# A change to a kernel

A Trainium2 kernel in raw Bass for eight cores. Each change is traced through the code before it is run; then its result is given, and at the end why.

## The inputs

From the reference program:

~~~python
D_MODEL = 1024
BATCH = 8
SEQ = 2048
DEPTH = 1
PLE_DIM = 256
D_FF = 2816
CONV_CH = 512
CONV_K = 3
SSM_WIDTH = 512
SSM_GROUP = 16
SSM_GROUPS = SSM_WIDTH // SSM_GROUP
SSM_STATE = 64
ALPHA = (2.0 * DEPTH) ** 0.25
BETA = (8.0 * DEPTH) ** -0.25
LN_EPS = 1e-5
IN_COLS = 3 * CONV_CH + SSM_WIDTH + 2 * D_MODEL
def setup_inputs(seed: int = 0) -> dict:
    key = jax.random.key(seed)
    ks = jax.random.split(key, 40)
    f32 = jnp.float32
    nrm = lambda k, shape, s: (jax.random.normal(k, shape, f32) * s)
    L = DEPTH
    def gain(k):
        return 1.0 + nrm(k, (L, D_MODEL), 0.01)
    def bias(k, n=D_MODEL):
        return nrm(k, (L, n), 0.01)
    n_idx = jnp.arange(SSM_STATE, dtype=f32)
    lam_re = -0.5 + nrm(ks[20], (L, SSM_GROUPS, SSM_STATE), 0.01)
    lam_im = math.pi * n_idx[None, None, :] + nrm(ks[21], (L, SSM_GROUPS, SSM_STATE), 0.01)
    log_step = jax.random.uniform(ks[22], (L, SSM_GROUPS), f32,
                                  math.log(0.001), math.log(0.1))
    return {
        "x": jax.random.normal(ks[0], (BATCH, SEQ, D_MODEL), f32),
        "p": jax.random.normal(ks[1], (DEPTH, BATCH, SEQ, PLE_DIM), f32),
        "ffn1_w_in": nrm(ks[2], (L, D_MODEL, 2 * D_FF), D_MODEL ** -0.5),
        "ffn1_w_out": nrm(ks[3], (L, D_FF, D_MODEL), BETA * D_FF ** -0.5),
        "ln1_g": gain(ks[4]),
        "ln1_b": bias(ks[5]),
        "mix_w_in": nrm(ks[6], (L, D_MODEL, IN_COLS), D_MODEL ** -0.5),
        "conv_w": nrm(ks[7], (L, CONV_K, CONV_CH), CONV_K ** -0.5),
        "conv_b": bias(ks[8], CONV_CH),
        "conv_w_out": nrm(ks[9], (L, CONV_CH, D_MODEL), BETA * CONV_CH ** -0.5),
        "ssm_lam_re": lam_re,
        "ssm_lam_im": lam_im,
        "ssm_log_step": log_step,
        "ssm_b_re": nrm(ks[23], (L, SSM_GROUPS, SSM_STATE, SSM_GROUP), (2.0 * SSM_GROUP) ** -0.5),
        "ssm_b_im": nrm(ks[24], (L, SSM_GROUPS, SSM_STATE, SSM_GROUP), (2.0 * SSM_GROUP) ** -0.5),
        "ssm_c_re": nrm(ks[25], (L, SSM_GROUPS, SSM_GROUP, SSM_STATE), (2.0 * SSM_STATE) ** -0.5),
        "ssm_c_im": nrm(ks[26], (L, SSM_GROUPS, SSM_GROUP, SSM_STATE), (2.0 * SSM_STATE) ** -0.5),
        "ssm_d": nrm(ks[27], (L, SSM_GROUPS, SSM_GROUP), 1.0),
        "ssm_w_glu": nrm(ks[28], (L, SSM_WIDTH, 2 * D_MODEL), BETA * SSM_WIDTH ** -0.5),
        "mix_w_out": nrm(ks[29], (L, D_MODEL, D_MODEL), BETA * D_MODEL ** -0.5),
        "ln2_g": gain(ks[10]),
        "ln2_b": bias(ks[11]),
        "ffn2_w_in": nrm(ks[12], (L, D_MODEL, 2 * D_FF), D_MODEL ** -0.5),
        "ffn2_w_out": nrm(ks[13], (L, D_FF, D_MODEL), BETA * D_FF ** -0.5),
        "ln3_g": gain(ks[14]),
        "ln3_b": bias(ks[15]),
        "ple_w_in": nrm(ks[16], (L, PLE_DIM, D_MODEL), BETA * PLE_DIM ** -0.5),
        "ple_w_gate": nrm(ks[17], (L, D_MODEL, D_MODEL), D_MODEL ** -0.5),
        "ln4_g": gain(ks[18]),
        "ln4_b": bias(ks[19]),
    }
~~~

## The kernel

This version passes the check below. Parts that the changes do not touch are left out, as marked.

~~~python
import math
from contextlib import ExitStack
import numpy as np
import concourse.bass as bass
import concourse.mybir as mybir
from concourse.bass_utils import run_bass_kernel_spmd
F32 = mybir.dt.float32
BF16 = mybir.dt.bfloat16
U8 = mybir.dt.uint8
AF = mybir.ActivationFunctionType
ALU = mybir.AluOpType
D = 1024
SEQ = 2048
DFF = 2816
NF = DFF // 128
NJ = NF // 2
PLE = 256
ALPHA = 2.0 ** 0.25
EPS = 1e-5
NCORES = 8
HOOK_J = 6
WCH = [(0, 6), (6, 12), (12, 17), (17, 22)]
KB = 1024
def chunk_of(k):
    return [i for i, (a, b) in enumerate(WCH) if a <= k < b][0]
def psum_order():
    out = []
    for m in range(2):
        for st in range(2):
            for j in range(NJ):
                for f in (2 * j, 2 * j + 1):
                    out += [("f", m, st, f, th) for th in range(2)]
                if m == 0 and st == 0 and j == HOOK_J:
                    out += [("pt", bk) for bk in range(8)]
                    out += [("tp", bk) for bk in range(8)]
            for s in range(9):
                if s < 8:
                    out.append(("o", m, st, s))
                if s > 0:
                    out += [("t", m, 1 + 2 * st, s - 1, kb) for kb in range(2)]
            if st == 0:
                out += [("cc", m, ct, th) for ct in range(4) for th in range(2)]
                out += [("su", m, s) for s in range(8)]
                out += [("cb", m, ct, th) for ct in range(4) for th in range(2)]
                out += [("ut", m, q) for q in range(8)]
                out += [("e", m, q) for q in range(8)]
                out += [("y", m, q) for q in range(8)]
                out += [("st", m, q) for q in range(4)]
                for ft in range(8):
                    for th in range(2):
                        out += [("mg", m, ft, th, i) for i in range(3)]
                for s in range(10):
                    if s < 8:
                        out.append(("mo", m, s))
                    if s > 1:
                        out += [("t", m, 2, s - 2, kb) for kb in range(2)]
        out += [("pl", m, s, hf) for s in range(8) for hf in range(2)]
    return out
PSN = {k: i for i, k in enumerate(psum_order())}
def weight_order():
    out = []
    for m in range(2):
        for st in range(2):
            out += [("f", m, st, j) for j in range(NJ)]
            if st == 0:
                out += [("cc", m, 0), ("cc", m, 1), ("su", m), ("cb", m)] + [("mg", m, ft) for ft in range(8)]
        out += [("pg", m, hf) for hf in range(2)]
    return out
WKEYS = weight_order()
WN = {k: i for i, k in enumerate(WKEYS)}
def last_use_of_weights(key):
# ... lines 72 to 78 left out
        return ("cb", key[1], 3, 1)
    if key[0] == "mg":
        return ("mg", key[1], key[2], 1, 2)
    return ("pl", key[1], 7, key[2])
def tile_no(m, ln, s):
    return (m * 4 + ln) * 8 + s
def build_program():
    nc = bass.Bass("TRN2", target_bir_lowering=False)
    es = ExitStack()
    def din(name, shape):
        return nc.dram_tensor(name, list(shape), F32, kind="ExternalInput").ap()
# ... lines 90 to 107 left out
    out_d = nc.dram_tensor("out", [SEQ, D], F32, kind="ExternalOutput").ap()
    OFF = {}
# ... lines 110 to 114 left out
    arena = es.enter_context(nc.sbuf_tensor("arena", [128, cur], U8))
    def view(off, dtype, shape):
        n = 1
        for s in shape:
            n *= s
        a = arena[:, off:off + n * (4 if dtype == F32 else 2)].bitcast(dtype)
        if len(shape) == 1:
            return a
        names = " ".join("d%d" % i for i in range(len(shape)))
        kw = {"d%d" % i: shape[i] for i in range(len(shape) - 1)}
        return a.rearrange("p (%s) -> p %s" % (names, names), **kw)
    mo = OFF["MISC"]
    def misc(shape, dtype=F32):
        nonlocal mo
        n = 1
        for s in shape:
            n *= s
        v = view(mo, dtype, shape)
        mo = (mo + n * (4 if dtype == F32 else 2) + 63) // 64 * 64
        return v
    R1o, R2o = OFF["R1"], OFF["R2"]
    X = view(OFF["X"], F32, [8, 1024])
    XT = view(OFF["XT"], BF16, [8, 1024])
    GB = view(OFF["GB"], F32, [2, 1024])
    H = view(R1o, BF16, [NF, 1024])
    WOUT = view(R2o, BF16, [NF, 1024])
    WS = [view(OFF["R3"] + 8 * KB * i, BF16, [4096]) for i in range(3)]
    WS8 = [w.rearrange("p (k c) -> p k c", k=8) for w in WS]
    TOEP = view(OFF["S5C"], BF16, [32, 128])
    PT = view(OFF["S5C"] + 8 * KB, BF16, [32, 2, 64])
    QT = view(OFF["S5C"] + 16 * KB, BF16, [32, 128])
    IDF = misc([128])
    IDB = misc([128], BF16)
    MASK4 = misc([512])
    CW = misc([4, 4])
    VH = misc([4, 8])
    SC = misc([16, 2])
    A1 = misc([16, 2])
    A2 = misc([16, 2])
    DSK = misc([32])
    LNS = [misc([4]) for _ in range(2)]
    LNA = [misc([4]) for _ in range(2)]
    HALFPI = misc([1])
    SM = misc([22, 16])
    PW16 = misc([2, 16, 16])
    A1C = misc([16, 2])
    A2C = misc([16, 2])
    PWF = misc([2, 16, 8])
    PWR = misc([2, 16, 8])
    TMPA = [misc([512]) for _ in range(2)]
    EPS4 = misc([1])
    EPS1 = misc([1])
    assert mo <= OFF["MISC"] + 16000
    GBs = view(OFF["GB"], F32, [6, 16, 16])
    PN = view(OFF["X"], F32, [16, 2, 128])
    QN = view(OFF["X"] + 16 * KB, F32, [16, 2, 128])
    PPB = view(OFF["X"] + 16 * KB, BF16, [16, 2, 128])
    TA = view(R1o + 32 * KB, F32, [16, 128])
    PPS = view(R1o + 32 * KB, BF16, [32, 128])
    TMASK = view(R1o + 40 * KB, F32, [512])
    TB = view(OFF["S5C"], F32, [16, 128])
    QB = view(OFF["S5C"], BF16, [16, 2, 128])
# ... lines 177 to 179 left out
    EE_ = view(R1o, F32, [16, 2, 128])
    SSTK = view(R1o, BF16, [32, 128])
    MG = view(R1o, BF16, [8, 1024])
    VV = view(R1o + 16 * KB, F32, [4, 8, 129])
    SS = view(R1o + 16 * KB, F32, [16, 2, 129])
    MT = [view(R1o + 16 * KB + 2 * KB * i, F32, [512]) for i in range(6)]
    CBZ = view(R1o + 33 * KB, BF16, [4, 1024])
# ... lines 187 to 189 left out
    UT = view(R2o, BF16, [32, 128])
    ST_ = view(R2o, BF16, [4, 1024])
    SBF = view(R2o + 8 * KB, BF16, [16, 2, 128])
    CB = view(R2o + 8 * KB, F32, [16, 2, 9])
    ZZ = view(R2o, F32, [4, 1024])
    STM = view(R2o + 16 * KB, BF16, [8, 512])
    WMO = view(R2o + 28 * KB, BF16, [8, 1024])
    WPI = view(R1o + 24 * KB, BF16, [2, 1024])
    PTT = view(R1o + 8 * KB, BF16, [2, 1024])
    EEt = [view(R1o + 12 * KB + 2 * KB * i, F32, [512]) for i in range(4)]
    EEp = [view(R1o + 12 * KB + 4 * KB * i, F32, [1024]) for i in range(2)]
    JUNK = view(R1o + 20 * KB, BF16, [1024])
    PSALL = es.enter_context(nc.psum_tensor("psall", [128, 4096], F32))
    def bank(key, h=0):
        b = 2 * (PSN[key] % 4) + h
        return PSALL[:, 512 * b:512 * b + 512]
    def pair(key):
        b = 2 * (PSN[key] % 4)
        return PSALL[:, 512 * b:512 * b + 1024]
    def sem(name):
        return es.enter_context(nc.semaphore(name))
    s_full = sem("psum_full")
# ... lines 212 to 214 left out
    s_gb = sem("gb_loaded")
# ... lines 216 to 229 left out
    s_a = sem("act_steps")
    s_sq = sem("square_done")
    s_var = sem("variance_done")
    s_z4 = sem("ple_sum_done")
    s_xn = sem("normalized")
    s_gm = sem("gain_done")
    s_y = sem("ln_done")
    s_ptan = sem("pro_act")
    s_ptdv = sem("pro_dve")
    s_tm = sem("mixer_tmp")
    s_scan = sem("scan_steps")
    s_sbf = sem("sbf_done")
    s_silu = sem("silu_done")
    s_sig = sem("sigmoid_done")
    s_conv = sem("conv_done")
    s_z0 = sem("conv_first_term")
    def full(eng, key):
        eng.wait_ge(s_full, PSN[key] + 1)
    def free(ins, key):
        ins.then_inc(s_free[PSN[key] % 4], 1)
    def wait_freed(eng, key):
        eng.wait_ge(s_free[PSN[key] % 4], PSN[key] // 4 + 1)
# ... lines 252 to 291 left out
    def pool_program(pool):
# ... lines 293 to 298 left out
        def slot_of(key):
# ... lines 300 to 302 left out
            return n % 3
        def load(key, src):
            i = slot_of(key)
            n = 3584 if key[0] == "mg" else 4096
            pool.dma_start(out=WS[i][:, 0:n], in_=src).then_inc(s_ws[i], 16)
        def load_wout(st, ci):
            a, b = WCH[ci]
            pool.dma_start(out=WOUT[:, a:b, :], in_=wo_d[st][:, a:b, :]).then_inc(s_wo[ci], 16)
        def load_xt(m, th):
            pool.dma_start(out=XT[:, :, th * 512:(th + 1) * 512],
                           in_=xt_d[m, th].rearrange("p (k c) -> p k c", k=8)).then_inc(s_xt[th], 16)
        def ln_pool(m, ln, s):
            n = tile_no(m, ln, s)
            if s == 0:
                pool.wait_ge(s_gb, 32 * (n // 8 + 1))
            pool.wait_ge(s_xn, n + 1)
            pool.tensor_tensor(X[:, s, :], X[:, s, :], GB[:, 0, :], ALU.mult).then_inc(s_gm, 1)
            pool.wait_ge(s_gm, n + 1)
            pool.tensor_tensor(X[:, s, :], X[:, s, :], GB[:, 1, :], ALU.add).then_inc(s_y, 1)
        load_xt(0, 0)
        load(("f", 0, 0, 0), wi_d[0][0])
        load_xt(0, 1)
        for j in (1, 2):
            load(("f", 0, 0, j), wi_d[0][j])
        for m in range(2):
            for st in range(2):
# ... lines 329 to 337 left out
                if st == 0:
                    for q in range(2):
                        load(("cc", m, q), mcc_d[q])
                    load(("su", m), msu_d)
                    for s in range(8):
                        ln_pool(m, 0, s)
                    full(pool, ("o", m, 0, 7))
                    pool.dma_start(out=WMO, in_=mwo_d).then_inc(s_wmo, 16)
                    load(("cb", m), mcb_d)
                    for ft in range(8):
                        load(("mg", m, ft), mmg_d[ft])
                    for j in range(3):
                        load(("f", m, 1, j), wi_d[1][j])
                    for s in range(8):
                        ln_pool(m, 1, s)
            for hf in range(2):
                load(("pg", m, hf), pwg_d[hf])
            if m == 0:
                load(("f", 1, 0, 0), wi_d[0][0])
            for s in range(8):
                ln_pool(m, 2, s)
            full(pool, ("o", m, 1, 7))
            pool.dma_start(out=PTT.rearrange("p k c -> p (k c)"), in_=pt_d[m]).then_inc(s_p, 16)
            pool.dma_start(out=WPI.rearrange("p k c -> p (k c)"), in_=pwi_d).then_inc(s_wpi, 16)
            for s in range(8):
                ln_pool(m, 3, s)
                if m == 0 and s % 4 == 3:
                    full(pool, ("pl", 0, s, 1))
                    load_xt(1, s // 4)
            if m == 0:
                for j in (1, 2):
                    load(("f", 1, 0, j), wi_d[0][j])
    def pe_program(pe):
        order = iter(psum_order())
        def take(key):
            assert next(order) == key, key
            n = PSN[key]
            if n >= 4:
                pe.wait_ge(s_free[n % 4], n // 4)
        def weights(key):
            i = WN[key] % 3
            pe.wait_ge(s_ws[i], 16 * (WN[key] // 3 + 1))
            return i
        def transposes(m, ln, s):
            for kb in range(2):
                take(("t", m, ln, s, kb))
                for kk in range(4):
                    k = 4 * kb + kk
                    ins = pe.transpose(bank(("t", m, ln, s, kb))[:, kk * 128:(kk + 1) * 128],
                                       X[:, s, k * 128:(k + 1) * 128], IDF)
                ins.then_inc(s_full, 1)
        def ffn(m, st):
            for j in range(NJ):
                w = WS8[weights(("f", m, st, j))]
                for fl in range(2):
                    for th in range(2):
                        key = ("f", m, st, 2 * j + fl, th)
                        if j == 0 and fl == 0 and st == 0:
                            pe.wait_ge(s_xt[th], 16 * (m + 1))
                        if j == 0 and fl == 0 and st == 1:
                            wait_freed(pe, ("t", m, 2, 4 * th + 3, 1))
                            wait_freed(pe, ("t", m, 2, 4 * th + 3, 0))
                        take(key)
                        for h in range(2):
                            for k in range(8):
                                ins = pe.matmul(bank(key, h), lhsT=w[:, k, 256 * h + fl * 128:256 * h + fl * 128 + 128],
                                                rhs=XT[:, k, th * 512:(th + 1) * 512], start=k == 0, stop=k == 7)
                        ins.then_inc(s_full, 1)
                if m == 0 and st == 0 and j == HOOK_J:
                    prologue()
            for s in range(9):
                if s < 8:
                    key = ("o", m, st, s)
                    take(key)
                    for h in range(2):
                        for k in range(NF):
                            if s % 4 == 0 and h == 0:
                                wait_freed(pe, ("f", m, st, k, s // 4))
                            if s == 0 and h == 0 and k in (0, 6, 12, 17):
                                pe.wait_ge(s_wo[chunk_of(k)], 16 * (2 * m + st + 1))
                            ins = pe.matmul(bank(key, h), lhsT=H[:, k, s * 128:(s + 1) * 128],
                                            rhs=WOUT[:, k, h * 512:(h + 1) * 512], start=k == 0, stop=k == NF - 1)
                    ins.then_inc(s_full, 1)
                if s > 0:
                    pe.wait_ge(s_y, tile_no(m, 2 * st, s - 1) + 1)
                    transposes(m, 1 + 2 * st, s - 1)
        def prologue():
            pe.wait_ge(s_ptdv, 1)
            for bk in range(8):
                take(("pt", bk))
                for i in range(4):
                    gp, ri = 2 * bk + i // 2, i % 2
                    ins = pe.transpose(bank(("pt", bk))[:, i * 128:(i + 1) * 128], PN[:, gp, ri, :], IDF)
                ins.then_inc(s_full, 1)
            pe.wait_ge(s_qt, 64)
            pe.wait_ge(s_pps, 64)
            for bk in range(8):
                take(("tp", bk))
                for gl in range(4):
                    g = 4 * bk + gl
                    ins = pe.matmul(bank(("tp", bk))[:, gl * 128:(gl + 1) * 128], lhsT=PPS[:, g, :], rhs=QT[:, g, :],
                                    start=True, stop=True)
                ins.then_inc(s_full, 1)
        def mixer(m):
            for ct in range(4):
                if ct % 2 == 0:
                    w = WS8[weights(("cc", m, ct // 2))]
                for th in range(2):
                    key = ("cc", m, ct, th)
                    if ct == 0:
                        wait_freed(pe, ("t", m, 1, 4 * th + 3, 0))
                        wait_freed(pe, ("t", m, 1, 4 * th + 3, 1))
                    take(key)
                    for h in range(2):
                        c0 = 256 * h + (ct % 2) * 128
                        for k in range(8):
                            ins = pe.matmul(bank(key, h), lhsT=w[:, k, c0:c0 + 128],
                                            rhs=XT[:, k, th * 512:(th + 1) * 512], start=k == 0, stop=k == 7)
                    ins.then_inc(s_full, 1)
            w = WS8[weights(("su", m))]
            for s in range(8):
# ... lines 459 to 538 left out
            for s in range(10):
                if s < 8:
# ... lines 541 to 544 left out
                    for h in range(2):
                        for k in range(8):
                            ins = pe.matmul(bank(key, h), lhsT=MG[:, k, s * 128:(s + 1) * 128],
                                            rhs=WMO[:, k, h * 512:(h + 1) * 512], start=k == 0, stop=k == 7)
                    ins.then_inc(s_full, 1)
                if s > 1:
                    pe.wait_ge(s_y, tile_no(m, 1, s - 2) + 1)
                    transposes(m, 2, s - 2)
        def ple(m):
            sl = [weights(("pg", m, 0)), weights(("pg", m, 1))]
            pe.wait_ge(s_p, 16 * (m + 1))
            pe.wait_ge(s_wpi, 16 * (m + 1))
            for s in range(8):
                for kb in range(2):
                    wait_freed(pe, ("t", m, 3, s, kb))
                for hf in range(2):
                    key = ("pl", m, s, hf)
                    take(key)
                    for kt in range(2):
                        pe.matmul(bank(key, 0), lhsT=PTT[:, kt, s * 128:(s + 1) * 128],
                                  rhs=WPI[:, kt, hf * 512:(hf + 1) * 512], start=kt == 0, stop=kt == 1)
                    for k in range(8):
                        ins = pe.matmul(bank(key, 1), lhsT=XT[:, k, s * 128:(s + 1) * 128],
                                        rhs=WS8[sl[hf]][:, k, :], start=k == 0, stop=k == 7)
                    ins.then_inc(s_full, 1)
        pe.wait_ge(s_idf, 2)
        pe.wait_ge(s_const, 2)
        for m in range(2):
            ffn(m, 0)
            mixer(m)
            ffn(m, 1)
            ple(m)
    def act_program(act):
        na = 0
        def evac_t(m, ln, s):
            key = ("t", m, ln, s, 0)
            full(act, key)
            free(act.activation(out=XT[:, 0:4, s * 128:(s + 1) * 128],
                                in_=bank(key).rearrange("p (a b) -> p a b", a=4), func=AF.Copy), key)
        def ln(m, l, s, src_key, epsap, junk):
            nonlocal na
            n = tile_no(m, l, s)
            sl = s % 2
            if src_key is None:
                act.wait_ge(s_z4, 8 * m + s + 1)
            else:
                wait_freed(act, src_key)
            act.activation(out=junk, in_=X[:, s, :], func=AF.Square, accum_out=LNA[sl][:, 0:1]).then_inc(s_sq, 1)
            act.wait_ge(s_var, n + 1)
            act.activation(out=LNA[sl][:, 1:2], in_=LNS[sl][:, 3:4], func=AF.Ln, bias=epsap).then_inc(s_a, 1)
            na += 1
            act.wait_ge(s_a, na)
            act.activation(out=LNA[sl][:, 2:3], in_=LNA[sl][:, 1:2], func=AF.Exp, scale=-0.5).then_inc(s_a, 1)
            na += 1
            act.wait_ge(s_a, na)
            act.activation(out=LNA[sl][:, 3:4], in_=LNS[sl][:, 1:2], func=AF.Identity,
                           scale=LNA[sl][:, 2:3]).then_inc(s_a, 1)
            na += 1
            act.wait_ge(s_a, na)
            act.activation(out=X[:, s, :], in_=X[:, s, :], func=AF.Identity, bias=LNA[sl][:, 3:4],
                           scale=LNA[sl][:, 2:3]).then_inc(s_xn, 1)
        def prologue_pe_part():
            for bk in range(8):
                key = ("pt", bk)
                full(act, key)
                for gpl in range(2):
                    gp = 2 * bk + gpl
                    ins = act.activation(out=PT[:, 2 * gp:2 * gp + 2, :, :],
                                         in_=bank(key)[:, gpl * 256:(gpl + 1) * 256].rearrange(
                                             "p (ri par n) -> p par ri n", ri=2, par=2), func=AF.Copy)
                free(ins, key)
            act.wait_ge(s_ptdv, 2)
            act.activation(out=PPB[:, :, 0, :], in_=TA, func=AF.Copy).then_inc(s_ptan, 1)
            act.activation(out=PPB[:, :, 1, :], in_=PN[:, :, 1, :], func=AF.Copy).then_inc(s_ptan, 1)
        def ffn(m, st):
            for f in range(NF):
                for th in range(2):
                    u = 2 * f + th
                    if m == 0 and st == 0 and f == 2 * HOOK_J + 2 and th == 0:
                        prologue_pe_part()
                    if m == 0 and st == 0 and u == 1:
                        act.wait_ge(s_par, 16)
                        act.activation(out=DT, in_=LS, func=AF.Exp).then_inc(s_ptan, 1)
                    if m == 0 and st == 0 and u == 2:
                        act.wait_ge(s_v, 2)
                        act.activation(out=MAG, in_=AA, func=AF.Exp, scale=1.0 / 32)
                        act.activation(out=ZI, in_=TH, func=AF.Sin, scale=1.0 / 32)
                        act.activation(out=ZR, in_=TH, func=AF.Sin, scale=1.0 / 32,
                                       bias=HALFPI).then_inc(s_ptan, 2)
                    key = ("f", m, st, f, th)
                    full(act, key)
                    if u >= 2:
                        wait_freed(act, ("f", m, st, (u - 2) // 2, th))
                    act.activation(out=TMPA[u % 2], in_=bank(key, 0), func=AF.Silu).then_inc(s_silu, 1)
                    if m == 0 and st == 0 and u == 4 * HOOK_J + 3:
                        act.wait_ge(s_ptdv, 1)
                        act.activation(out=QB, in_=QN, func=AF.Copy).then_inc(s_ptan, 1)
            for s in range(8):
                if s == 0:
                    wait_freed(act, ("f", m, st, NF - 1, 1))
                    wait_freed(act, ("f", m, st, NF - 1, 0))
                ln(m, 2 * st, s, ("o", m, st, s), EPS4, TMPA[0].bitcast(BF16))
                if s > 0:
                    evac_t(m, 1 + 2 * st, s - 1)
            evac_t(m, 1 + 2 * st, 7)
        def mixer(m):
            for ct in range(4):
                for th in range(2):
# ... lines 653 to 655 left out
                    if u >= 2:
                        wait_freed(act, ("cc", m, (u - 2) // 2, th))
                    act.activation(out=TMPA[u % 2], in_=bank(key, 1), func=AF.Copy).then_inc(s_silu, 1)
            for s in range(0, 8, 2):
                key = ("su", m, s)
# ... lines 661 to 695 left out
            for ft in range(8):
                for th in range(2):
# ... lines 698 to 702 left out
                    full(act, k0)
                    act.activation(out=t1, in_=bank(k0, 0), func=AF.Sigmoid).then_inc(s_sig, 1)
                    free(act.activation(out=t2, in_=bank(k0, 1), func=AF.Sigmoid), k0)
                    full(act, k1)
                    act.activation(out=t3, in_=bank(k1, 0), func=AF.Sigmoid).then_inc(s_sig, 1)
            for s in range(8):
                ln(m, 1, s, ("mo", m, s), EPS1, TMPA[0].bitcast(BF16))
                if s > 1:
                    evac_t(m, 2, s - 2)
            evac_t(m, 2, 6)
            evac_t(m, 2, 7)
        def ple(m):
            for s in range(8):
                for hf in range(2):
                    u = 2 * s + hf
                    key = ("pl", m, s, hf)
                    full(act, key)
                    if u >= 2:
                        wait_freed(act, ("pl", m, (u - 2) // 2, hf))
                    act.activation(out=TMPA[u % 2], in_=bank(key, 1), func=AF.Sigmoid).then_inc(s_sig, 1)
                ln(m, 3, s, None, EPS1, JUNK)
        act.wait_ge(s_const, 2)
        for m in range(2):
            ffn(m, 0)
# ... lines 727 to 729 left out
    def dve_program(dve):
        nv = 0
        def chain(ins):
            nonlocal nv
            ins.then_inc(s_v, 1)
            nv += 1
            dve.wait_ge(s_v, nv)
        def tt(o, a, b, op):
            chain(dve.tensor_tensor(o, a, b, op))
        def ts(o, a, s1, s2, op0, op1=None):
            if s2 is None:
                chain(dve.tensor_scalar(o, a, s1, None, op0))
            else:
                chain(dve.tensor_scalar(o, a, s1, s2, op0, op1))
        def cp(o, a):
            chain(dve.tensor_copy(o, a))
        def evac_t(m, ln, s):
            key = ("t", m, ln, s, 1)
            full(dve, key)
            free(dve.tensor_copy(XT[:, 4:8, s * 128:(s + 1) * 128], bank(key).rearrange("p (a b) -> p a b", a=4)), key)
        def ln(m, l, s, src, src_key, scal):
            n = tile_no(m, l, s)
            sl = s % 2
            if n >= 2:
                dve.wait_ge(s_xn, n - 1)
            if l == 0:
                dve.wait_ge(s_x[s], 16 * (m + 1))
            if src_key is not None:
                full(dve, src_key)
            ins = dve.scalar_tensor_tensor(out=X[:, s, :], in0=X[:, s, :], scalar=scal, in1=src, op0=ALU.mult,
                                           op1=ALU.add, accum_out=LNS[sl][:, 0:1])
            if src_key is None:
                ins.then_inc(s_z4, 1)
                dve.wait_ge(s_z4, 8 * m + s + 1)
            else:
                free(ins, src_key)
                wait_freed(dve, src_key)
            ts(LNS[sl][:, 1:2], LNS[sl][:, 0:1], -1.0 / 1024, None, ALU.mult)
            tt(LNS[sl][:, 2:3], LNS[sl][:, 1:2], LNS[sl][:, 1:2], ALU.mult)
            dve.wait_ge(s_sq, n + 1)
            dve.scalar_tensor_tensor(out=LNS[sl][:, 3:4], in0=LNA[sl][:, 0:1], scalar=1.0 / 1024, in1=LNS[sl][:, 2:3],
                                     op0=ALU.mult, op1=ALU.subtract).then_inc(s_var, 1)
        def prologue():
            dve.wait_ge(s_ptan, 1)
            tt(AA, LR, DT, ALU.mult)
            tt(TH, LI, DT, ALU.mult)
# ... lines 776 to 854 left out
            def v4(ap):
                return ap.rearrange("p g (s j) -> p g s j", s=8)
            def pw_b(pw, ri):
                return pw[:, ri, :, :].unsqueeze(3).broadcast_to([128, 16, 8, 16])
            def bc_b(x):
                return x.unsqueeze(2).broadcast_to([128, 16, 8, 16])
# ... lines 861 to 879 left out
        def prologue_pe_part():
            dve.wait_ge(s_qt, 64)
            irb = IR.unsqueeze(2).broadcast_to([128, 16, 128])
            iib = II.unsqueeze(2).broadcast_to([128, 16, 128])
            Pr, Pi = PN[:, :, 0, :], PN[:, :, 1, :]
            full(dve, ("pt", 7))
            tt(TA, Pr, irb, ALU.mult)
            tt(TB, Pi, iib, ALU.mult)
            tt(TA, TA, TB, ALU.subtract)
            tt(TB, Pi, irb, ALU.mult)
            tt(Pr, Pr, iib, ALU.mult)
            dve.tensor_tensor(Pi, TB, Pr, ALU.add).then_inc(s_ptdv, 1)
            dve.wait_ge(s_ptdv, 2)
            for bk in range(8):
                key = ("tp", bk)
                full(dve, key)
                if bk > 0:
                    wait_freed(dve, ("tp", bk - 1))
                tt(TMASK, bank(key), MASK4, ALU.mult)
                for gl in range(4):
                    g = 4 * bk + gl
                    ins = dve.scalar_tensor_tensor(out=TOEP[:, g, :], in0=IDF, scalar=DSK[:, g:g + 1],
                                                   in1=TMASK[:, gl * 128:(gl + 1) * 128], op0=ALU.mult, op1=ALU.add)
                free(ins, key)
        def ffn(m, st):
            steps = prologue() if m == 0 and st == 0 else iter(())
            for f in range(NF):
                for th in range(2):
                    u = 2 * f + th
                    key = ("f", m, st, f, th)
                    full(dve, key)
                    dve.wait_ge(s_silu, (2 * m + st) * 44 + 8 * (m + st) + u + 1)
                    free(dve.tensor_tensor(H[:, f, th * 512:(th + 1) * 512], TMPA[u % 2], bank(key, 1), ALU.mult), key)
                    next(steps, None)
                    if m == 0 and st == 0 and u == 4 * HOOK_J + 3:
                        for _ in steps:
                            pass
                        prologue_pe_part()
            for s in range(8):
                ln(m, 2 * st, s, pair(("o", m, st, s)), ("o", m, st, s), 2 * ALPHA)
                if s > 0:
                    evac_t(m, 1 + 2 * st, s - 1)
            evac_t(m, 1 + 2 * st, 7)
        def mixer(m):
            for ct in range(4):
                for th in range(2):
# ... lines 926 to 962 left out
            def bv(ap4, off):
                return ap4[:, :, :, off:off + 113:16]
# ... lines 965 to 1008 left out
            for ft in range(8):
                for th in range(2):
                    u = 2 * ft + th
                    hs = slice(th * 512, (th + 1) * 512)
                    k0, k1, k2 = [("mg", m, ft, th, i) for i in range(3)]
                    t1, t2, t3 = MT[3 * (u % 2):3 * (u % 2) + 3]
                    dve.wait_ge(s_sig, 48 * m + 2 * u + 2)
                    full(dve, k2)
                    free(dve.tensor_tensor(t1, bank(k2), t1, ALU.mult), k2)
                    free(dve.tensor_tensor(t3, bank(k1, 1), t3, ALU.mult), k1)
                    wait_freed(dve, k1)
                    tt(t2, t3, t2, ALU.mult)
                    wait_freed(dve, k2)
                    dve.tensor_tensor(MG[:, ft, hs], t1, t2, ALU.add).then_inc(s_tm, 1)
            for s in range(8):
                ln(m, 1, s, pair(("mo", m, s)), ("mo", m, s), ALPHA)
                if s > 1:
                    evac_t(m, 2, s - 2)
            evac_t(m, 2, 6)
            evac_t(m, 2, 7)
        def ple(m):
            for s in range(8):
                for hf in range(2):
                    u = 2 * s + hf
                    key = ("pl", m, s, hf)
                    full(dve, key)
                    dve.wait_ge(s_sig, 48 * m + 32 + u + 1)
                    free(dve.tensor_tensor(EEt[2 * (s % 2) + hf], bank(key, 0), TMPA[u % 2], ALU.mult), key)
                for hf in range(2):
                    wait_freed(dve, ("pl", m, s, hf))
                ln(m, 3, s, EEp[s % 2], None, ALPHA)
        dve.memset(IDF, 1.0)
        dve.memset(MASK4, 1.0)
        dve.memset(HALFPI, math.pi / 2)
        dve.memset(EPS4, 4 * EPS)
        dve.memset(EPS1, EPS)
        dve.memset(VH, 0.0)
        dve.memset(SC, 0.0).then_inc(s_const, 1)
        dve.wait_ge(s_idf, 2)
        dve.tensor_copy(IDB, IDF).then_inc(s_const, 1)
        for m in range(2):
            ffn(m, 0)
# ... lines 1051 to 1060 left out
_NC_CACHE = {}
def kernel(**inputs):
# ... lines 1063 to 1067 left out
    def rows(a):
        return a.reshape(-1, 128, a.shape[1]).transpose(1, 0, 2)
    def flat(a, lead):
        return np.ascontiguousarray(a).reshape(a.shape[:lead] + (-1,))
    def by_state(a):
        return a.reshape((16, 2, 64) + a.shape[2:]).transpose((1, 2, 0) + tuple(range(3, a.ndim + 1))).reshape(
            (128, 16) + a.shape[2:])
# ... lines 1075 to 1096 left out
    shared["ssm_d"] = np.ascontiguousarray(np.tile(f["ssm_d"].T, (8, 1)))
# ... lines 1098 to 1111 left out
~~~

## The check

Each version is built for the chip and then run in the instruction-level simulator with its race detector on. The run must end, and the outputs must be finite and agree with the reference within bounds. A version can fail by a data race, a semaphore race, a deadlock, NaN or inf, wrong values, a read of memory that it has not written, or a refusal by the build. The simulator fills memory that was never written with NaN and refuses most reads of bytes that still belong to an earlier tile.

## Change 1, to the kernel above

~~~diff
--- before.py
+++ after.py
@@ -37,7 +37,7 @@
                 if s < 8:
                     out.append(("o", m, st, s))
                 if s > 0:
-                    out += [("t", m, 1 + 2 * st, s - 1, kb) for kb in range(2)]
+                    out.append(("t", m, 1 + 2 * st, s - 1))
             if st == 0:
                 out += [("cc", m, ct, th) for ct in range(4) for th in range(2)]
                 out += [("su", m, s) for s in range(8)]
@@ -53,8 +53,8 @@
                     if s < 8:
                         out.append(("mo", m, s))
                     if s > 1:
-                        out += [("t", m, 2, s - 2, kb) for kb in range(2)]
-        out += [("pl", m, s, hf) for s in range(8) for hf in range(2)]
+                        out.append(("t", m, 2, s - 2))
+        out += [(k, m, s) for s in range(8) for k in ("pg", "pe")]
     return out
 PSN = {k: i for i, k in enumerate(psum_order())}
 def weight_order():
@@ -79,7 +79,7 @@
         return ("cb", key[1], 3, 1)
     if key[0] == "mg":
         return ("mg", key[1], key[2], 1, 2)
-    return ("pl", key[1], 7, key[2])
+    return ("pg", key[1], 7)
 def tile_no(m, ln, s):
     return (m * 4 + ln) * 8 + s
 def build_program():
@@ -145,25 +145,28 @@
     QT = view(OFF["S5C"] + 16 * KB, BF16, [32, 128])
     IDF = misc([128])
     IDB = misc([128], BF16)
+    XBo = mo
     MASK4 = misc([512])
+    PWF = misc([2, 16, 8])
+    PWR = misc([2, 16, 8])
+    XB = [view(XBo + 2 * KB * i, BF16, [1024]) for i in range(2)]
     CW = misc([4, 4])
     VH = misc([4, 8])
     SC = misc([16, 2])
     A1 = misc([16, 2])
     A2 = misc([16, 2])
     DSK = misc([32])
-    LNS = [misc([4]) for _ in range(2)]
-    LNA = [misc([4]) for _ in range(2)]
+    LNS = [misc([6]) for _ in range(2)]
     HALFPI = misc([1])
     SM = misc([22, 16])
     PW16 = misc([2, 16, 16])
     A1C = misc([16, 2])
     A2C = misc([16, 2])
-    PWF = misc([2, 16, 8])
-    PWR = misc([2, 16, 8])
+    TO = mo
     TMPA = [misc([512]) for _ in range(2)]
     EPS4 = misc([1])
     EPS1 = misc([1])
+    MHALF = misc([1])
     assert mo <= OFF["MISC"] + 16000
     GBs = view(OFF["GB"], F32, [6, 16, 16])
     PN = view(OFF["X"], F32, [16, 2, 128])
@@ -196,9 +199,8 @@
     WMO = view(R2o + 28 * KB, BF16, [8, 1024])
     WPI = view(R1o + 24 * KB, BF16, [2, 1024])
     PTT = view(R1o + 8 * KB, BF16, [2, 1024])
-    EEt = [view(R1o + 12 * KB + 2 * KB * i, F32, [512]) for i in range(4)]
     EEp = [view(R1o + 12 * KB + 4 * KB * i, F32, [1024]) for i in range(2)]
-    JUNK = view(R1o + 20 * KB, BF16, [1024])
+    T_LN = [view(TO, F32, [1024])] * 3 + [view(R1o + 20 * KB, F32, [1024])]
     PSALL = es.enter_context(nc.psum_tensor("psall", [128, 4096], F32))
     def bank(key, h=0):
         b = 2 * (PSN[key] % 4) + h
@@ -231,9 +233,9 @@
     s_sq = sem("square_done")
     s_var = sem("variance_done")
     s_z4 = sem("ple_sum_done")
-    s_xn = sem("normalized")
-    s_gm = sem("gain_done")
+    s_rstd = sem("rstd_done")
     s_y = sem("ln_done")
+    s_xb = sem("xb_cast")
     s_ptan = sem("pro_act")
     s_ptdv = sem("pro_dve")
     s_tm = sem("mixer_tmp")
@@ -311,14 +313,11 @@
         def load_xt(m, th):
             pool.dma_start(out=XT[:, :, th * 512:(th + 1) * 512],
                            in_=xt_d[m, th].rearrange("p (k c) -> p k c", k=8)).then_inc(s_xt[th], 16)
-        def ln_pool(m, ln, s):
+        def rstd(m, ln, s):
             n = tile_no(m, ln, s)
-            if s == 0:
-                pool.wait_ge(s_gb, 32 * (n // 8 + 1))
-            pool.wait_ge(s_xn, n + 1)
-            pool.tensor_tensor(X[:, s, :], X[:, s, :], GB[:, 0, :], ALU.mult).then_inc(s_gm, 1)
-            pool.wait_ge(s_gm, n + 1)
-            pool.tensor_tensor(X[:, s, :], X[:, s, :], GB[:, 1, :], ALU.add).then_inc(s_y, 1)
+            st = LNS[n % 2]
+            pool.wait_ge(s_var, n + 1)
+            pool.tensor_tensor(st[:, 5:6], st[:, 3:4], MHALF, ALU.pow).then_inc(s_rstd, 1)
         load_xt(0, 0)
         load(("f", 0, 0, 0), wi_d[0][0])
         load_xt(0, 1)
@@ -340,7 +339,7 @@
                         load(("cc", m, q), mcc_d[q])
                     load(("su", m), msu_d)
                     for s in range(8):
-                        ln_pool(m, 0, s)
+                        rstd(m, 0, s)
                     full(pool, ("o", m, 0, 7))
                     pool.dma_start(out=WMO, in_=mwo_d).then_inc(s_wmo, 16)
                     load(("cb", m), mcb_d)
@@ -349,20 +348,20 @@
                     for j in range(3):
                         load(("f", m, 1, j), wi_d[1][j])
                     for s in range(8):
-                        ln_pool(m, 1, s)
+                        rstd(m, 1, s)
             for hf in range(2):
                 load(("pg", m, hf), pwg_d[hf])
             if m == 0:
                 load(("f", 1, 0, 0), wi_d[0][0])
             for s in range(8):
-                ln_pool(m, 2, s)
+                rstd(m, 2, s)
             full(pool, ("o", m, 1, 7))
             pool.dma_start(out=PTT.rearrange("p k c -> p (k c)"), in_=pt_d[m]).then_inc(s_p, 16)
             pool.dma_start(out=WPI.rearrange("p k c -> p (k c)"), in_=pwi_d).then_inc(s_wpi, 16)
             for s in range(8):
-                ln_pool(m, 3, s)
+                rstd(m, 3, s)
                 if m == 0 and s % 4 == 3:
-                    full(pool, ("pl", 0, s, 1))
+                    full(pool, ("pg", 0, s))
                     load_xt(1, s // 4)
             if m == 0:
                 for j in (1, 2):
@@ -379,13 +378,14 @@
             pe.wait_ge(s_ws[i], 16 * (WN[key] // 3 + 1))
             return i
         def transposes(m, ln, s):
-            for kb in range(2):
-                take(("t", m, ln, s, kb))
-                for kk in range(4):
-                    k = 4 * kb + kk
-                    ins = pe.transpose(bank(("t", m, ln, s, kb))[:, kk * 128:(kk + 1) * 128],
-                                       X[:, s, k * 128:(k + 1) * 128], IDF)
-                ins.then_inc(s_full, 1)
+            key = ("t", m, ln, s)
+            n = tile_no(m, ln - 1, s)
+            pe.wait_ge(s_xb, 24 * m + 8 * (ln - 1) + s + 1)
+            take(key)
+            psb = bank(key).bitcast(BF16)
+            for k in range(8):
+                ins = pe.transpose(psb[:, k * 128:(k + 1) * 128], XB[n % 2][:, k * 128:(k + 1) * 128], IDB)
+            ins.then_inc(s_full, 1)
         def ffn(m, st):
             for j in range(NJ):
                 w = WS8[weights(("f", m, st, j))]
@@ -395,8 +395,8 @@
                         if j == 0 and fl == 0 and st == 0:
                             pe.wait_ge(s_xt[th], 16 * (m + 1))
                         if j == 0 and fl == 0 and st == 1:
-                            wait_freed(pe, ("t", m, 2, 4 * th + 3, 1))
-                            wait_freed(pe, ("t", m, 2, 4 * th + 3, 0))
+                            for i in range(4):
+                                wait_freed(pe, ("t", m, 2, 4 * th + i))
                         take(key)
                         for h in range(2):
                             for k in range(8):
@@ -419,7 +419,6 @@
                                             rhs=WOUT[:, k, h * 512:(h + 1) * 512], start=k == 0, stop=k == NF - 1)
                     ins.then_inc(s_full, 1)
                 if s > 0:
-                    pe.wait_ge(s_y, tile_no(m, 2 * st, s - 1) + 1)
                     transposes(m, 1 + 2 * st, s - 1)
         def prologue():
             pe.wait_ge(s_ptdv, 1)
@@ -445,8 +444,8 @@
                 for th in range(2):
                     key = ("cc", m, ct, th)
                     if ct == 0:
-                        wait_freed(pe, ("t", m, 1, 4 * th + 3, 0))
-                        wait_freed(pe, ("t", m, 1, 4 * th + 3, 1))
+                        for i in range(4):
+                            wait_freed(pe, ("t", m, 1, 4 * th + i))
                     take(key)
                     for h in range(2):
                         c0 = 256 * h + (ct % 2) * 128
@@ -548,25 +547,27 @@
                                             rhs=WMO[:, k, h * 512:(h + 1) * 512], start=k == 0, stop=k == 7)
                     ins.then_inc(s_full, 1)
                 if s > 1:
-                    pe.wait_ge(s_y, tile_no(m, 1, s - 2) + 1)
                     transposes(m, 2, s - 2)
         def ple(m):
             sl = [weights(("pg", m, 0)), weights(("pg", m, 1))]
             pe.wait_ge(s_p, 16 * (m + 1))
             pe.wait_ge(s_wpi, 16 * (m + 1))
             for s in range(8):
-                for kb in range(2):
-                    wait_freed(pe, ("t", m, 3, s, kb))
+                wait_freed(pe, ("t", m, 3, s))
+                key = ("pg", m, s)
+                take(key)
                 for hf in range(2):
-                    key = ("pl", m, s, hf)
-                    take(key)
+                    for k in range(8):
+                        ins = pe.matmul(bank(key, hf), lhsT=XT[:, k, s * 128:(s + 1) * 128],
+                                        rhs=WS8[sl[hf]][:, k, :], start=k == 0, stop=k == 7)
+                ins.then_inc(s_full, 1)
+                key = ("pe", m, s)
+                take(key)
+                for hf in range(2):
                     for kt in range(2):
-                        pe.matmul(bank(key, 0), lhsT=PTT[:, kt, s * 128:(s + 1) * 128],
-                                  rhs=WPI[:, kt, hf * 512:(hf + 1) * 512], start=kt == 0, stop=kt == 1)
-                    for k in range(8):
-                        ins = pe.matmul(bank(key, 1), lhsT=XT[:, k, s * 128:(s + 1) * 128],
-                                        rhs=WS8[sl[hf]][:, k, :], start=k == 0, stop=k == 7)
-                    ins.then_inc(s_full, 1)
+                        ins = pe.matmul(bank(key, hf), lhsT=PTT[:, kt, s * 128:(s + 1) * 128],
+                                        rhs=WPI[:, kt, hf * 512:(hf + 1) * 512], start=kt == 0, stop=kt == 1)
+                ins.then_inc(s_full, 1)
         pe.wait_ge(s_idf, 2)
         pe.wait_ge(s_const, 2)
         for m in range(2):
@@ -575,34 +576,24 @@
             ffn(m, 1)
             ple(m)
     def act_program(act):
-        na = 0
         def evac_t(m, ln, s):
-            key = ("t", m, ln, s, 0)
+            key = ("t", m, ln, s)
             full(act, key)
-            free(act.activation(out=XT[:, 0:4, s * 128:(s + 1) * 128],
-                                in_=bank(key).rearrange("p (a b) -> p a b", a=4), func=AF.Copy), key)
-        def ln(m, l, s, src_key, epsap, junk):
-            nonlocal na
+            free(act.activation(out=XT[:, :, s * 128:(s + 1) * 128],
+                                in_=bank(key).bitcast(BF16).rearrange("p (a b) -> p a b", a=8), func=AF.Copy), key)
+        def square(m, l, s, src_key):
             n = tile_no(m, l, s)
-            sl = s % 2
             if src_key is None:
                 act.wait_ge(s_z4, 8 * m + s + 1)
             else:
                 wait_freed(act, src_key)
-            act.activation(out=junk, in_=X[:, s, :], func=AF.Square, accum_out=LNA[sl][:, 0:1]).then_inc(s_sq, 1)
-            act.wait_ge(s_var, n + 1)
-            act.activation(out=LNA[sl][:, 1:2], in_=LNS[sl][:, 3:4], func=AF.Ln, bias=epsap).then_inc(s_a, 1)
-            na += 1
-            act.wait_ge(s_a, na)
-            act.activation(out=LNA[sl][:, 2:3], in_=LNA[sl][:, 1:2], func=AF.Exp, scale=-0.5).then_inc(s_a, 1)
-            na += 1
-            act.wait_ge(s_a, na)
-            act.activation(out=LNA[sl][:, 3:4], in_=LNS[sl][:, 1:2], func=AF.Identity,
-                           scale=LNA[sl][:, 2:3]).then_inc(s_a, 1)
-            na += 1
-            act.wait_ge(s_a, na)
-            act.activation(out=X[:, s, :], in_=X[:, s, :], func=AF.Identity, bias=LNA[sl][:, 3:4],
-                           scale=LNA[sl][:, 2:3]).then_inc(s_xn, 1)
+            if s >= 2 and l < 3:
+                full(act, ("t", m, l + 1, s - 2))
+            act.activation(out=XB[n % 2], in_=X[:, s, :], func=AF.Square, accum_out=LNS[n % 2][:, 4:5]).then_inc(s_sq, 1)
+        def cast(m, l, s):
+            n = tile_no(m, l, s)
+            act.wait_ge(s_y, n + 1)
+            act.activation(out=XB[n % 2], in_=X[:, s, :], func=AF.Copy).then_inc(s_xb, 1)
         def prologue_pe_part():
             for bk in range(8):
                 key = ("pt", bk)
@@ -640,12 +631,10 @@
                         act.wait_ge(s_ptdv, 1)
                         act.activation(out=QB, in_=QN, func=AF.Copy).then_inc(s_ptan, 1)
             for s in range(8):
-                if s == 0:
-                    wait_freed(act, ("f", m, st, NF - 1, 1))
-                    wait_freed(act, ("f", m, st, NF - 1, 0))
-                ln(m, 2 * st, s, ("o", m, st, s), EPS4, TMPA[0].bitcast(BF16))
+                square(m, 2 * st, s, ("o", m, st, s))
                 if s > 0:
                     evac_t(m, 1 + 2 * st, s - 1)
+                cast(m, 2 * st, s)
             evac_t(m, 1 + 2 * st, 7)
         def mixer(m):
             for ct in range(4):
@@ -706,21 +695,20 @@
                     full(act, k1)
                     act.activation(out=t3, in_=bank(k1, 0), func=AF.Sigmoid).then_inc(s_sig, 1)
             for s in range(8):
-                ln(m, 1, s, ("mo", m, s), EPS1, TMPA[0].bitcast(BF16))
+                square(m, 1, s, ("mo", m, s))
                 if s > 1:
                     evac_t(m, 2, s - 2)
+                cast(m, 1, s)
             evac_t(m, 2, 6)
             evac_t(m, 2, 7)
         def ple(m):
             for s in range(8):
-                for hf in range(2):
-                    u = 2 * s + hf
-                    key = ("pl", m, s, hf)
-                    full(act, key)
-                    if u >= 2:
-                        wait_freed(act, ("pl", m, (u - 2) // 2, hf))
-                    act.activation(out=TMPA[u % 2], in_=bank(key, 1), func=AF.Sigmoid).then_inc(s_sig, 1)
-                ln(m, 3, s, None, EPS1, JUNK)
+                key = ("pg", m, s)
+                full(act, key)
+                if s >= 2:
+                    act.wait_ge(s_z4, 8 * m + s - 1)
+                free(act.activation(out=EEp[s % 2], in_=pair(key), func=AF.Sigmoid), key)
+                square(m, 3, s, None)
         act.wait_ge(s_const, 2)
         for m in range(2):
             ffn(m, 0)
@@ -743,32 +731,34 @@
                 chain(dve.tensor_scalar(o, a, s1, s2, op0, op1))
         def cp(o, a):
             chain(dve.tensor_copy(o, a))
-        def evac_t(m, ln, s):
-            key = ("t", m, ln, s, 1)
-            full(dve, key)
-            free(dve.tensor_copy(XT[:, 4:8, s * 128:(s + 1) * 128], bank(key).rearrange("p (a b) -> p a b", a=4)), key)
-        def ln(m, l, s, src, src_key, scal):
+        def ln(m, l, s, src, src_key, scal, eps):
             n = tile_no(m, l, s)
-            sl = s % 2
-            if n >= 2:
-                dve.wait_ge(s_xn, n - 1)
+            st = LNS[n % 2]
             if l == 0:
                 dve.wait_ge(s_x[s], 16 * (m + 1))
             if src_key is not None:
                 full(dve, src_key)
             ins = dve.scalar_tensor_tensor(out=X[:, s, :], in0=X[:, s, :], scalar=scal, in1=src, op0=ALU.mult,
-                                           op1=ALU.add, accum_out=LNS[sl][:, 0:1])
+                                           op1=ALU.add, accum_out=st[:, 0:1])
             if src_key is None:
                 ins.then_inc(s_z4, 1)
                 dve.wait_ge(s_z4, 8 * m + s + 1)
             else:
                 free(ins, src_key)
                 wait_freed(dve, src_key)
-            ts(LNS[sl][:, 1:2], LNS[sl][:, 0:1], -1.0 / 1024, None, ALU.mult)
-            tt(LNS[sl][:, 2:3], LNS[sl][:, 1:2], LNS[sl][:, 1:2], ALU.mult)
+            ts(st[:, 1:2], st[:, 0:1], -1.0 / 1024, None, ALU.mult)
+            chain(dve.scalar_tensor_tensor(out=st[:, 2:3], in0=st[:, 1:2], scalar=st[:, 1:2], in1=eps, op0=ALU.mult,
+                                           op1=ALU.subtract))
+            if s == 0:
+                dve.wait_ge(s_gb, 32 * (n // 8 + 1))
+            chain(dve.scalar_tensor_tensor(out=T_LN[l], in0=X[:, s, :], scalar=st[:, 1:2], in1=GB[:, 0, :], op0=ALU.add,
+                                           op1=ALU.mult))
             dve.wait_ge(s_sq, n + 1)
-            dve.scalar_tensor_tensor(out=LNS[sl][:, 3:4], in0=LNA[sl][:, 0:1], scalar=1.0 / 1024, in1=LNS[sl][:, 2:3],
+            dve.scalar_tensor_tensor(out=st[:, 3:4], in0=st[:, 4:5], scalar=1.0 / 1024, in1=st[:, 2:3],
                                      op0=ALU.mult, op1=ALU.subtract).then_inc(s_var, 1)
+            dve.wait_ge(s_rstd, n + 1)
+            dve.scalar_tensor_tensor(out=X[:, s, :], in0=T_LN[l], scalar=st[:, 5:6], in1=GB[:, 1, :], op0=ALU.mult,
+                                     op1=ALU.add).then_inc(s_y, 1)
         def prologue():
             dve.wait_ge(s_ptan, 1)
             tt(AA, LR, DT, ALU.mult)
@@ -916,10 +906,7 @@
                             pass
                         prologue_pe_part()
             for s in range(8):
-                ln(m, 2 * st, s, pair(("o", m, st, s)), ("o", m, st, s), 2 * ALPHA)
-                if s > 0:
-                    evac_t(m, 1 + 2 * st, s - 1)
-            evac_t(m, 1 + 2 * st, 7)
+                ln(m, 2 * st, s, pair(("o", m, st, s)), ("o", m, st, s), 2 * ALPHA, EPS4)
         def mixer(m):
             for ct in range(4):
                 for th in range(2):
@@ -1012,7 +999,7 @@
                     hs = slice(th * 512, (th + 1) * 512)
                     k0, k1, k2 = [("mg", m, ft, th, i) for i in range(3)]
                     t1, t2, t3 = MT[3 * (u % 2):3 * (u % 2) + 3]
-                    dve.wait_ge(s_sig, 48 * m + 2 * u + 2)
+                    dve.wait_ge(s_sig, 32 * m + 2 * u + 2)
                     full(dve, k2)
                     free(dve.tensor_tensor(t1, bank(k2), t1, ALU.mult), k2)
                     free(dve.tensor_tensor(t3, bank(k1, 1), t3, ALU.mult), k1)
@@ -1021,27 +1008,21 @@
                     wait_freed(dve, k2)
                     dve.tensor_tensor(MG[:, ft, hs], t1, t2, ALU.add).then_inc(s_tm, 1)
             for s in range(8):
-                ln(m, 1, s, pair(("mo", m, s)), ("mo", m, s), ALPHA)
-                if s > 1:
-                    evac_t(m, 2, s - 2)
-            evac_t(m, 2, 6)
-            evac_t(m, 2, 7)
+                ln(m, 1, s, pair(("mo", m, s)), ("mo", m, s), ALPHA, EPS1)
         def ple(m):
             for s in range(8):
-                for hf in range(2):
-                    u = 2 * s + hf
-                    key = ("pl", m, s, hf)
-                    full(dve, key)
-                    dve.wait_ge(s_sig, 48 * m + 32 + u + 1)
-                    free(dve.tensor_tensor(EEt[2 * (s % 2) + hf], bank(key, 0), TMPA[u % 2], ALU.mult), key)
-                for hf in range(2):
-                    wait_freed(dve, ("pl", m, s, hf))
-                ln(m, 3, s, EEp[s % 2], None, ALPHA)
+                key = ("pe", m, s)
+                full(dve, key)
+                wait_freed(dve, ("pg", m, s))
+                free(dve.tensor_tensor(EEp[s % 2], pair(key), EEp[s % 2], ALU.mult), key)
+                wait_freed(dve, key)
+                ln(m, 3, s, EEp[s % 2], None, ALPHA, EPS1)
         dve.memset(IDF, 1.0)
         dve.memset(MASK4, 1.0)
         dve.memset(HALFPI, math.pi / 2)
         dve.memset(EPS4, 4 * EPS)
         dve.memset(EPS1, EPS)
+        dve.memset(MHALF, -0.5)
         dve.memset(VH, 0.0)
         dve.memset(SC, 0.0).then_inc(s_const, 1)
         dve.wait_ge(s_idf, 2)
~~~

### Trace

1. Diff in order.
- `psum_order`: each `("t",…)` pair becomes one key; the `pl` keys become `("pg",m,s)`, `("pe",m,s)`.
- `last_use_of_weights`: `pg` weights end at `("pg",m,7)`.
- Misc space: PWF and PWR move behind MASK4; XB[0], XB[1] overlay the three; LNS widens to 6; LNA goes; TO marks TMPA; MHALF is new.
- R1 views: EEt and JUNK go; `T_LN` is TMPA for l=0..2 and R1o+20 KB for l=3.
- Semaphores: s_xn and s_gm go; s_rstd and s_xb come.
- Pool: `rstd` replaces `ln_pool`; `load_xt(1,·)` waits on `pg`.
- PE: bf16 transposes from XB; four `wait_freed` per half; `ple` split into pg and pe.
- ACT: `square`, `cast`, a whole-tile `evac_t`, one sigmoid per tile.
- DVE: `ln` does the whole normalisation; `evac_t` goes; s_sig offset is 32·m; MHALF memset.

2. Key order. PE emits o0, o1, t0, o2, t1 …, and `take` asserts that order. In `ple`, pg0, pe0, pg1, pe1 match `for s … for k in ("pg","pe")`. Each key is freed once: t by ACT, pg by ACT, pe by DVE. Increments on one s_free are ordered because PE's `take` of key n waits for key n-4, so `wait_freed` counts remain exact.

3. XB bytes. MASK4 is 2048 B, PWF and PWR 1024 B each, all multiples of 64. XB[0] is exactly MASK4, XB[1] exactly PWF plus PWR. First overwrite is `square(0,0,0)`, after DVE freed o0. DVE's printed MASK4 reads are in `prologue_pe_part`, issued in the f loop before that, with results chained. The PWF and PWR accesses are in left-out prologue lines; only their helper `pw_b` is seen there.

4. XB reuse. Could ACT overwrite XB[0] at s=2 while PE transposes tile 0? `square` has `if s >= 2 and l < 3: full(act, ("t", m, l + 1, s - 2))`, which closes it. For s=0,1 of the next l, ACT has evacuated t6 and t7. For l=3 XB is only ACT's discard, after all t3 evacuations. Cast after square on the same buffer: cast waits s_y, which follows DVE's s_sq wait.

5. s_xb counts. Casts occur for l=0,1,2, 24 per m. First: m=0, ln=1, s=0 waits 1. Middle: m=0, ln=2, s=3 waits 8+3+1=12, the twelfth cast. Last: m=1, ln=3, s=7 waits 24+16+8=48. PE uses `XB[n % 2]` with l=ln-1, the same parity.

6. Transpose operands. XB, IDB and the bitcast PSUM output are all bf16; 8·128 elements of 2 B fill one 2 KiB bank. The Trainium skill's PSUM page says transposes write the input dtype, and that 2-byte elements are written as pairs in whole words; unit step and even runs of 128 satisfy that. It also says ScalarE may read any dtype from PSUM. The evacuation splits into 8×128 and writes `XT[:, :, s*128…]`. IDB is covered by PE's `s_const` wait.

7. XT ordering. For st=1, th=0 PE waits t0..t3 freed, and th=1 waits t4..t7; `cc` does the same, and `ple` waits each s. ACT's overwrite follows `full` of a later PE instruction, and the PSUM page has matmuls completing in order. `load_xt(1,0)` waits `("pg",0,3)`, the last reader of columns 0..511; `load_xt(1,1)` waits `("pg",0,7)`.

8. LN arithmetic. st1=-mean; st2=mean²-eps; st3=sumsq/1024-st2=var+eps; st5=st3^-0.5. T=(x-mean)·g, then X=T·st5+b. EPS4 goes with the 2·ALPHA scaling. Each DVE read of a fresh scalar follows a chain, `wait_freed`, s_z4, s_sq or s_rstd wait.

9. LN slots. Could ACT's accumulator for tile n overwrite st4 before tile n-2's variance reads it? DVE waited s_rstd ≥ n-1, which needs s_var of n-2, before freeing tile n's source (or raising s_z4); closed. st3 reuse against Pool closes on the same s_rstd wait. Pool's new st5 follows s_var of n, behind the final use of n-2 in DVE's FIFO.

10. T_LN over TMPA. 2·2048 B contiguous equals one 4096 B view. DVE's last H products read TMPA before the first T write. ACT's next TMPA write, u=0 in `cc` or the next ffn, follows `cast(…,7)`, which waits s_y of that tile. T_LN[3] is R1o+20..24 KB, between EEp (12..20) and WPI (24..28). H there was read before `full(pe)`. Mixer lines using TMPA between are partly left out.

11. X hazards. Final writes follow s_sq, so square's read is done. Does the next l overwrite X[s] before cast reads it? Cast raises s_xb, PE waits for it, and later o/mo/pe completion gates DVE. That chain is closed. GB reads in both DVE instructions precede s_y; the reload in `sp_program` is left out.

12. PLE. ACT writes EEp[s%2] with `s_z4 ≥ 8m+s-1`, which is tile s-2's sum. DVE waits `wait_freed(pg)`, multiplies in place with the pe pair, then waits `wait_freed(key)`. hf 0 and 1 are the two banks, the two 512 halves. s_sig now gets only the mixer's 32 per m: m=1, u=0 waits 34; last u=15 waits 64.

13. Deadlock. DVE now waits on Pool. Before `rstd(m,1,0)` Pool loads f(m,1,2), which needs mg 7's slot; PE passes mg before mo, so it ends. Before `rstd(m,2,·)`, f(1,0,0) needs f10's slot, used before o. In l=3, `full(pg,0,3)` needs pg1's slot freed by ACT at s=1, already passed. In ffn, ACT at s=1 does sq1, evac t0, cast1; t0 needs o1 and cast0 only. With mo, sq2 needs t0, which needs mo2 and cast0. No cycle appears.

14. New operands. Pool's `ALU.pow` takes SBUF fp32 [128,1] tensors only, so no PSUM rule is met; the Trainium skill does not say whether pow is accepted there. MHALF is memset on DVE long before s_var lets Pool read it. Space: LNS keeps its 64 B padding, LNA drops 128 B, MHALF adds 64 B. Removal of `na` is checked only where ACT's lines are printed.

15. Weighing. No printed line leaves an unordered access, a missed count or a cycle. The riskiest new access is the XB overwrite by `square`, closed by `full(act, ("t", m, l + 1, s - 2))`. Residual doubt lies in pow on Pool and in the left-out uses of PWF, PWR and TMPA. The version is expected to pass.

Verdict before the run: it passes the check (chance of passing: 86 in 100).

### Result

The version passed the check.

## Why change 1 passed

A near version deadlocked:

~~~text
DeadlockException: Deadlock detected!
simulate(): machine quiescent with 5 timeline(s) still parked — deadlock:
  Core 0: ACT waits for DVE, DVE waits for ACT.
  Core 0: ACT is stuck at I-9392 (EventSemaphore, just before kernel.py:693): mixer_tmp (Sem151) is 16 and must be >= 17. DVE I-12157 (TensorTensor, kernel.py:1009) would add 1, but comes 8 instructions after I-12149, where DVE is stuck; 15 more instructions would add to it.
[cut]
~~~

From that version to this one:

~~~diff
--- before.py
+++ after.py
@@ -1000,5 +1000,5 @@
                     k0, k1, k2 = [("mg", m, ft, th, i) for i in range(3)]
                     t1, t2, t3 = MT[3 * (u % 2):3 * (u % 2) + 3]
-                    dve.wait_ge(s_sig, 48 * m + 2 * u + 2)
+                    dve.wait_ge(s_sig, 32 * m + 2 * u + 2)
                     full(dve, k2)
                     free(dve.tensor_tensor(t1, bank(k2), t1, ALU.mult), k2)
~~~

The easiest place to break was the `s_sig` count across the two passes of `m`. The mixer's ACT loop raises `s_sig` on t1 and on t3, two per (ft, th), so 8·2·2 = 32 per `m`. The old `ple` added 16 more, one per (s, hf), which made 48. The change gives that sigmoid's increment to `free(..., key)` on `pg`, so `s_sig` gains only 32 per `m`. The line `dve.wait_ge(s_sig, 32 * m + 2 * u + 2)` follows that.

The near version kept `48 * m`. At m=0 both terms are 0 and nothing shows. At m=1, u=0 DVE waits for 50, while 32 remain from m=0. ACT can add only as far as its own `s_tm` wait lets it: the message has ACT stuck with mixer_tmp at 16, needing 17, and 16 is one pass of `then_inc(s_tm, 1)` on MG. ACT is therefore likely at the third unit of m=1, with `s_sig` near 36. DVE is parked 8 instructions before the TensorTensor that would add the seventeenth, which fits that `wait_ge`. ACT's waiting line itself is left out.

The trace in hindsight. The forecast was right. Step 12 decided it: 32 increments per `m`, waits of 34 at m=1, u=0 and 64 at u=15, all recounted and right. Step 14 says "LNA drops 128 B, MHALF adds 64 B" and "LNS keeps its 64 B padding": these are right on recount. Step 13's "f(1,0,0) needs f10's slot" holds: the weight order runs `f` 10, `pg` 0, `pg` 1, `f`(1,0,0), and slots repeat every three, so it does need the slot of f 10. Steps 3, 10 and 11 rested partly on left-out lines, and step 14 left `ALU.pow` on Pool open; the pass settles these for the checker, not for a chip (not run).

To carry over. When a change removes an instruction that increments a semaphore, recount the per-pass total and check every constant offset in the remaining waits, at the second pass as well as the first, where the offset is multiplied by zero.
